# Conformer-style trunk with stick-breaking attention, in split float32r matmuls

A Trainium2 kernel in raw Bass, and a series of changes to it. Each change is traced through the code, then its result is given.

The kernel runs four gated feed-forward blocks, a convolution and spatial-mixing block, and a 16-head attention block over 512 tokens of width 1024, keeping the residual in `x_res`. SP streams weight chunks into the two slots of `stage`; ACT copies each chunk to `w_hi` and DVE subtracts to form `w_lo`, so that `three` can multiply high and low parts on PE. In the attention loop PE projects queries and keys into bank 6, scores heads alternately into banks 0 to 2 and 3 to 5, and sums the attended values in bank 7. ACT computes the log and exponential steps, DVE forms `keep` and splits it and `prob` into high and low parts, and GpSimd masks the diagonals. Counting semaphores such as `w_lo_made`, `proj_scaled`, `keep_made` and `x_added` order the engines.

## The inputs

The reference program's inputs, by name, type and shape:

~~~text
x: float32 [1, 512, 1024]
g_ffn1: float32 [2, 1024]
w_ffn1_gate: float32 [2, 1024, 2816]
w_ffn1_up: float32 [2, 1024, 2816]
w_ffn1_down: float32 [2, 2816, 1024]
g_mix: float32 [2, 1024]
w_in_ab: float32 [1, 1024, 2048]
conv_w: float32 [1, 31, 512]
conv_b: float32 [1, 512]
ln_a_g: float32 [1, 512]
ln_a_b: float32 [1, 512]
ln_v_g: float32 [1, 4, 128]
ln_v_b: float32 [1, 4, 128]
sp_w: float32 [1, 4, 128, 128]
sp_b: float32 [1, 4, 128]
w_out_ab: float32 [1, 1024, 1024]
w_qkv: float32 [1, 1024, 3072]
w_o: float32 [1, 1024, 1024]
g_ffn2: float32 [2, 1024]
w_ffn2_gate: float32 [2, 1024, 2816]
w_ffn2_up: float32 [2, 1024, 2816]
w_ffn2_down: float32 [2, 2816, 1024]
g_final: float32 [1024]
~~~

## The kernel

This version passes the check below. Parts that the changes do not touch are left out, as marked.

~~~python
from contextlib import ExitStack
import concourse.bass as bass
from concourse import mybir
F32 = mybir.dt.float32
F32R = mybir.dt.float32r
ALU = mybir.AluOpType
ACT = mybir.ActivationFunctionType
AX = mybir.AxisListType
P = 128
S = 512
D = 1024
DT = D // P
TT = S // P
FF = 2816
FT = FF // P
HK = FT // 2
CA = 512
CT = CA // P
TAPS = 31
PAD = TAPS - 1
GB = 4
HEADS = 16
DH = 64
EPS = 1e-6
SLOT = 16 * P
FFN_CHUNKS = FT + 2 * DT
CONV_CHUNKS = 12
ATT_CHUNKS = 16
C_FFN = [0, FFN_CHUNKS + CONV_CHUNKS, 2 * FFN_CHUNKS + CONV_CHUNKS,
         3 * FFN_CHUNKS + CONV_CHUNKS + ATT_CHUNKS]
C_CONV = FFN_CHUNKS
C_ATT = 3 * FFN_CHUNKS + CONV_CHUNKS
CHUNKS = 4 * FFN_CHUNKS + CONV_CHUNKS + ATT_CHUNKS
NORM_FFN = [0, 2, 3, 5]
NORM_CONV, NORM_ATT, NORM_FINAL = 1, 4, 6
GAIN_ROW = [0, 2 * DT, 4 * DT, DT, 3 * DT, 5 * DT, 6 * DT]
ROW_LN_G, ROW_LN_B, ROW_CONV_B = 7 * DT, 7 * DT + CT, 7 * DT + 2 * CT
PARAM_ROWS = 7 * DT + 3 * CT
TAPS_AT = [10, 10, 10, 12, 6, 6, 6, 6, 10]
KEY_COLS = [S - P * b for b in range(TT)]
KEY_OFF = [0, 512, 1024, 896]
SCORES = 1280
EXP_LN_SET = 6
def trunk_kernel(nc, x, g_ffn1, w_ffn1_gate, w_ffn1_up, w_ffn1_down, g_mix, w_in_ab, conv_w, conv_b,
# ... lines 45 to 47 left out
    with ctx:
        def sb(name, shape, dt=F32, scope=ctx):
            return scope.enter_context(nc.sbuf_tensor(name, shape, dt))
        def sem(name):
            return ctx.enter_context(nc.semaphore(name))
# ... lines 53 to 71 left out
        ps = ctx.enter_context(nc.psum_tensor("ps", [P, 8, 512], F32))
# ... lines 73 to 101 left out
        with ExitStack() as att_scope:
# ... lines 103 to 106 left out
            qk_lo = sb("qk_lo", [P, 2, 2, S], F32R, att_scope)
            keep = sb("keep", [P, SCORES], scope=att_scope)
            keep_hi = sb("keep_hi", [P, SCORES], F32R, att_scope)
            keep_lo = sb("keep_lo", [P, SCORES], F32R, att_scope)
# ... lines 111 to 184 left out
        scores_summed = sem("scores_summed")
        log1p_made = sem("log1p_made")
        keep_made = sem("keep_made")
        keep_masked = sem("keep_masked")
        keep_hi_made = sem("keep_hi_made")
# ... lines 190 to 212 left out
        def rows_of(w, k0, k1, cols):
            return w.rearrange("(k p) f -> p k f", p=P)[:, k0:k1, cols]
        def three(pe, to, a_hi, a_lo, b_hi, b_lo, start, stop=False):
            pe.matmul(to, a_hi, b_hi, start=start, stop=False, skip_group_check=True)
            pe.matmul(to, a_hi, b_lo, start=False, stop=False, skip_group_check=True)
            return pe.matmul(to, a_lo, b_hi, start=False, stop=stop, skip_group_check=True)
# ... lines 219 to 221 left out
            def free_slot(c):
                sp.wait_ge(w_hi_made, c - 1)
                sp.wait_ge(w_lo_made, c - 1)
            def load(slot, first, second):
                for n, src in enumerate((first, second)):
                    k, cols = src.shape[1], src.shape[2]
                    at = n * first.shape[1] * cols
                    sp.dma_start(stage[:, slot, at:at + k * cols].rearrange("p (k f) -> p k f", k=k),
                                 src).then_inc(w_loaded[slot], 16)
# ... lines 231 to 233 left out
                def pair(f, slot):
                    load(slot, rows_of(w_gate, 0, DT, bass.ds(f * P, P)), rows_of(w_up, 0, DT, bass.ds(f * P, P)))
# ... lines 236 to 249 left out
            def load_cols(c, w, k0, k1, col0, cols):
                free_slot(c)
                mid = (k0 + k1) // 2
                load(c % 2, rows_of(w, k0, mid, slice(col0, col0 + cols)),
                     rows_of(w, mid, k1, slice(col0, col0 + cols)))
            def load_pair(c, w, col_a, col_b):
                free_slot(c)
                load(c % 2, rows_of(w, 0, DT, slice(col_a, col_a + P)), rows_of(w, 0, DT, slice(col_b, col_b + P)))
# ... lines 258 to 290 left out
        def _(pe):
            def sum_squares():
                return pe.matmul(ps[:, 6, :], ones[:, :], ssq[:, :], start=True, stop=True)
            def sum_squares_tok():
                for t in range(TT):
                    mm = pe.matmul(ps[:, 7, t:t + 1], ssq[:, t * P:(t + 1) * P], ones[:, 0:1], start=True, stop=True)
                return mm
            def tile(slot, n):
                return w_hi[:, slot, n * P:(n + 1) * P], w_lo[:, slot, n * P:(n + 1) * P]
            def pair_chunk(slot, banks, norm=None, tok=False, wait_x=None):
                for k in range(DT):
                    if wait_x is not None:
                        pe.wait_ge(xg_lo_made, wait_x * DT + k + 1)
                    for n in range(2):
                        mm = three(pe, ps[:, banks[n], :], *tile(slot, n * DT + k),
                                   xg_hi[:, k, :], xg_lo[:, k, :], start=(k == 0), stop=(k == DT - 1))
                    if norm is not None and k == 5:
                        pe.wait_ge(ssq_added, (norm + 1) * DT)
                        sum_squares().then_inc(ssq_summed, 1)
# ... lines 310 to 312 left out
            def ffn(n):
# ... lines 314 to 322 left out
                with pe.Fori(0, DT // 2) as i:
                    for q in range(2):
                        pe.wait_ge(x_ready, 2 * i + ((norm + 1) * DT + q - 1))
                        for s in range(2):
                            pe.wait_ge(w_lo_made, 4 * i + (c0 + FT + 2 * q + s + 1))
                            for k in range(HK):
                                if s == 1 and k == HK - 1:
                                    pe.wait_ge(hid_lo_made, f0 + FT)
                                elif s == 0 and k == 0:
                                    pe.wait_ge(hid_lo_made, f0 + FT - 1)
                                h = s * HK + k
# ... lines 334 to 336 left out
            def v_chunk(slot, k0, bank0, stop, wait_x=None):
                for k in range(4):
                    if wait_x is not None:
                        pe.wait_ge(xg_lo_made, wait_x * DT + k0 + k + 1)
                    w_h, w_l = w_hi[:, slot, k * 512:(k + 1) * 512], w_lo[:, slot, k * 512:(k + 1) * 512]
                    for t in range(TT):
                        mm = three(pe, ps[:, bank0 + t, :], xg_hi[:, k0 + k, t * P:(t + 1) * P],
                                   xg_lo[:, k0 + k, t * P:(t + 1) * P], w_h, w_l,
                                   start=(k0 + k == 0), stop=(k0 + k == DT - 1))
                return mm
# ... lines 347 to 431 left out
            def project(n):
                slot = (n // 2) % 2
                pe.wait_ge(w_lo_made, c0 + 5 + n // 2)
                if n == 0:
                    pe.wait_ge(v_lo_made, 2 * TT)
                else:
                    pe.wait_ge(proj_scaled, n)
                for k in range(DT):
                    mm = three(pe, ps[:, 6, :], *tile(slot, (n % 2) * DT + k), xg_hi[:, k, :], xg_lo[:, k, :],
                               start=(k == 0), stop=(k == DT - 1))
                mm.then_inc(w_used if n % 2 else proj_summed, 1)
            def zcols(h, b, skip=0):
                at = 3 * (h % 2) * 512 + KEY_OFF[b] + skip * P
                return ps[:, :, :].rearrange("p a c -> p (a c)")[:, at:at + KEY_COLS[b] - skip * P]
            def scores(h):
                j, r0 = h // 2, DH * (h % 2)
                pe.wait_ge(proj_lo_made, 2 * j + 2)
                if h >= 2:
                    pe.wait_ge(prob_made, h - 1)
                for b in range(TT):
                    r = slice(r0, r0 + DH)
                    mm = three(pe, zcols(h, b), qk_hi[r, j % 2, 1, b * P:(b + 1) * P],
                               qk_lo[r, j % 2, 1, b * P:(b + 1) * P], qk_hi[r, j % 2, 0, b * P:S],
                               qk_lo[r, j % 2, 0, b * P:S], start=(b < 3))
                mm.then_inc(scores_summed, 1)
# ... lines 457 to 469 left out
            def attend(h):
                j = h // 2
                pe.wait_ge(prob_lo_made, h + 1)
                if h >= 1:
                    pe.wait_ge(o_copied, h)
                for b in range(TT):
                    off = KEY_OFF[b]
                    cols = slice(off, off + KEY_COLS[b])
                    mm = three(pe, ps[:, 7, b * P:S], v_hi[:, b, j * P:(j + 1) * P], v_lo[:, b, j * P:(j + 1) * P],
                               prob_hi[:, cols], prob_lo[:, cols], start=(b == 0), stop=(b == TT - 1))
                mm.then_inc(att_summed, 1)
# ... lines 481 to 492 left out
            def out_part(q):
                if q:
                    pe.wait_ge(x_added, DT + q)
                else:
                    pe.wait_ge(proj_scaled, HEADS)
                out_tile(q, 6)
            for n in range(3):
                project(n)
            for h in range(HEADS + 2):
                if h < HEADS:
                    scores(h)
                if h >= 13 and h < 17:
                    out_part(2 * (h - 13))
                if 1 <= h <= HEADS:
                    suffix(h - 1)
                if h >= 2:
                    attend(h - 2)
                if h + 3 < HEADS:
                    project(h + 3)
                if h >= 13 and h < 17:
                    out_part(2 * (h - 13) + 1)
            for j in range(DT):
                if j >= 4:
                    pe.wait_ge(x_ready, NORM_FFN[3] * DT + j - 3)
                elif j == 2:
                    pe.wait_ge(x_added, 2 * DT)
                out_tile(DT + j, 4 + j % 4)
# ... lines 520 to 523 left out
            for t in range(TT):
                for half in range(2):
                    n = 2 * t + half
                    for m in range(4):
                        pe.wait_ge(y_fin_made, 4 * half + m + 1)
                        if n == 7 and m == 0:
                            pe.wait_ge(fin_scaled, 1)
                        mm = pe.transpose(ps[:, order[n], m * P:(m + 1) * P],
# ... lines 532 to 534 left out
        def _(act):
            steps = [0]
            def step(ins):
                steps[0] += 1
                ins.then_inc(act_step, 1)
                act.wait_ge(act_step, steps[0])
            def split_hi(c, slot, loads, cols=SLOT):
                act.wait_ge(w_loaded[slot], loads)
                act.wait_ge(w_used, c - 1)
                act.activation(w_hi[:, slot, 0:cols], stage[:, slot, 0:cols], ACT.Copy).then_inc(w_hi_made, 1)
            def split_static(c, cols=SLOT):
                if c < CHUNKS:
                    act.wait_ge(w_loaded[c % 2], 32 * (c // 2 + 1))
                    if c >= 2:
                        act.wait_ge(w_used, c - 1)
                    act.activation(w_hi[:, c % 2, 0:cols], stage[:, c % 2, 0:cols], ACT.Copy).then_inc(w_hi_made, 1)
            def x_tile(n, j, ready):
                act.wait_ge(x_ready, ready)
                act.activation(xg_hi[:, bass.ds(j, 1), :].rearrange("p a s -> p (a s)"),
                               x_res[:, bass.ds(j, 1), :].rearrange("p a s -> p (a s)"), ACT.Copy,
                               scale=params[:, bass.ds(j + GAIN_ROW[n], 1)]).then_inc(xg_hi_made, 1)
            def token_rms(n):
                act.wait_ge(ssq_summed, n + 1)
                act.activation(rms[:, :], ps[:, 6, :], ACT.Sqrt, bias=eps_col[:, 0:1], scale=1.0 / D).then_inc(rms_made, 1)
            def token_rms_tok(n):
                act.wait_ge(tok_summed, n)
                act.activation(tok_rms[:, :], ps[:, 7, 0:TT], ACT.Sqrt, bias=eps_col[:, 0:1],
                               scale=1.0 / D).then_inc(tok_rms_made, 1)
            def hidden(f, count, s):
                act.wait_ge(gate_scaled, count)
                act.activation(gate[:, s, :], gate[:, s, :], ACT.Silu).then_inc(silu_made, 1)
                act.wait_ge(gated, count)
                act.activation(hid_hi[:, bass.ds(f, 1), :].rearrange("p a s -> p (a s)"), up[:, s, :],
                               ACT.Copy).then_inc(hid_hi_made, 1)
# ... lines 569 to 599 left out
            def final_tile(j, ready):
                act.wait_ge(ssq_added, ready)
                act.activation(x_res[:, bass.ds(j, 1), :].rearrange("p a s -> p (a s)"),
                               x_res[:, bass.ds(j, 1), :].rearrange("p a s -> p (a s)"), ACT.Copy,
                               scale=params[:, bass.ds(j + GAIN_ROW[NORM_FINAL], 1)]).then_inc(y_fin_made, 1)
# ... lines 605 to 616 left out
            c0 = C_CONV
            for i in range(CT):
                split_static(c0 + i + 1)
                if i == 0:
                    token_rms(NORM_CONV)
                    token_rms_tok(1)
                act.wait_ge(a_gate_scaled, i + 1)
                act.activation(g_buf[:, 0, :], g_buf[:, 0, :], ACT.Sigmoid).then_inc(a_sigmoid, 1)
            split_static(c0 + 5)
            split_static(c0 + 6)
            for t in range(TT):
                act.wait_ge(v_centred, t + 1)
                act.activation(u[:, t, :], v_cen[:, t].rearrange("p g c -> p (g c)"), ACT.Square).then_inc(v_squared, 1)
            split_static(c0 + 7)
            act.wait_ge(v_stat_made, 1)
            act.activation(v_stat[:, :, :], v_stat[:, :, :], ACT.Sqrt, bias=eps_col[:, 0:1], scale=1.0 / P).then_inc(v_std_made, 1)
            split_static(c0 + 8)
            for t in range(TT):
                act.wait_ge(v_normed, t + 1)
                act.activation(v_n_hi[:, t, :], v_cen[:, t].rearrange("p g c -> p (g c)"), ACT.Copy).then_inc(v_n_hi_made, 1)
            for g in range(GB):
                act.wait_ge(b_made, g + 1)
                act.activation(ab_hi[:, CT + g, :], u[:, g, :], ACT.Copy).then_inc(b_hi_made, 1)
            split_static(c0 + 9)
            split_static(c0 + 10)
            split_static(c0 + 11)
            for i in range(CT):
                act.wait_ge(y_centred, i + 1)
                act.activation(v_cen[:, i].rearrange("p g c -> p (g c)"), y[:, i, :], ACT.Square).then_inc(y_squared, 1)
            act.wait_ge(y_var_sum, 1)
            act.activation(rms[:, :], ps[:, 5, :], ACT.Sqrt, bias=eps_col[:, 0:1], scale=1.0 / CA).then_inc(y_std_made, 1)
            for i in range(CT):
                act.wait_ge(y_normed, i + 1)
                act.activation(y[:, i, :], y[:, i, :], ACT.Silu, scale=params[:, ROW_LN_G + i:ROW_LN_G + i + 1],
                               bias=params[:, ROW_LN_B + i:ROW_LN_B + i + 1]).then_inc(a_silu, 1)
                act.wait_ge(a_silu, i + 1)
                act.activation(ab_hi[:, i, :], y[:, i, :], ACT.Copy).then_inc(a_hi_made, 1)
            for j in range(4):
                x_tile(2, j, 2 * DT + j + 1)
            split_static(c0 + 12)
            for j in range(4, DT):
                x_tile(2, j, 2 * DT + j + 1)
            ffn(1)
            ffn(2)
            c0 = C_ATT
            for n in range(4):
                split_static(c0 + n + 1)
                if n == 0:
                    token_rms(NORM_ATT)
                    token_rms_tok(2)
                if n % 2:
                    half = n // 2
                    act.wait_ge(tok_rinv_made, 2)
                    act.wait_ge(w_used, c0 + n + 1)
                    for t in range(TT):
                        act.activation(v_hi[:, t, half * 512:(half + 1) * 512], ps[:, 4 * half + t, :], ACT.Copy,
                                       scale=tok_rinv[:, t:t + 1]).then_inc(v_hi_made, 1)
            def split_proj(n):
                act.wait_ge(proj_scaled, n + 1)
                act.activation(qk_hi[:, (n // 2) % 2, n % 2, :], qk_f[:, :], ACT.Copy).then_inc(proj_hi_made, 1)
            def zall(h):
                at = 3 * (h % 2) * 512
                return ps[:, :, :].rearrange("p a c -> p (a c)")[:, at:at + SCORES]
            def split_out(j):
                act.wait_ge(o_copied, 2 * j + 2)
                act.activation(v_hi[:, :, j * P:(j + 1) * P], o_att[:, j, :].rearrange("p (t c) -> p t c", t=TT),
                               ACT.Copy).then_inc(o_hi_made, 1)
            act.add_instruction(mybir.InstLoadActFuncSet(
                name=nc.get_next_instruction_name(), engine=mybir.EngineType.Activation, act_func_set_id=EXP_LN_SET))
            split_proj(0)
            split_proj(1)
            split_static(c0 + 5)
            for h in range(HEADS + 2):
                if h + 2 < HEADS:
                    split_proj(h + 2)
                if h < HEADS:
                    act.wait_ge(scores_summed, h + 1)
                    if h >= 1:
                        act.wait_ge(keep_lo_made, h)
                    step(act.activation(keep[:, :], zall(h), ACT.Abs))
                    step(act.activation(keep[:, :], keep[:, :], ACT.Exp, scale=-1.0))
                    act.activation(keep[:, :], keep[:, :], ACT.Ln, bias=1.0).then_inc(log1p_made, 1)
                if 1 <= h <= HEADS:
                    act.wait_ge(suffix_summed, h)
                    if h >= 2:
                        act.wait_ge(prob_lo_made, h - 1)
                    act.activation(prob[:, :], zall(h - 1), ACT.Exp).then_inc(prob_made, 1)
                if h >= 2:
                    act.wait_ge(att_summed, h - 1)
                    r = slice(DH * (h % 2), DH * (h % 2) + DH)
                    act.activation(o_att[r, (h - 2) // 2, :], ps[r, 7, :], ACT.Copy).then_inc(o_copied, 1)
                if h % 2 == 0 and h <= 14 or h == 15:
                    split_static(c0 + 6 + (h + 1) // 2)
                if h >= 3 and h % 2:
                    split_out((h - 3) // 2)
            for j in range(DT):
                if j % 4 == 0:
                    split_static(c0 + 15 + j // 4)
                x_tile(5, j, 5 * DT + j + 1)
            ffn(3)
            token_rms_tok(3)
            for n in range(1, 8, 2):
                act.wait_ge(tok_rinv_made, 3)
                act.wait_ge(fin_turned, n + 1)
                t, half = n // 2, n % 2
                act.wait_ge(fin_scaled, n)
                act.activation(out_tok[:, t, half * 512:(half + 1) * 512], ps[:, [0, 1, 2, 3, 4, 5, 6, 0][n], :], ACT.Copy,
                               scale=tok_rinv[:, t:t + 1]).then_inc(fin_scaled, 1)
        @block.vector
        def _(dve):
            steps = [0]
            def step(ins):
                steps[0] += 1
                ins.then_inc(dve_step, 1)
                dve.wait_ge(dve_step, steps[0])
                return ins
            def split_lo(c, slot, cols=SLOT):
                dve.wait_ge(w_hi_made, c + 1)
                dve.tensor_tensor(w_lo[:, slot, 0:cols], stage[:, slot, 0:cols],
                                  w_hi[:, slot, 0:cols].bitcast(F32), ALU.subtract).then_inc(w_lo_made, 1)
            def split_static(c, cols=SLOT):
                if c < CHUNKS:
                    split_lo(c, c % 2, cols)
            def x_low(n, j, made):
                dve.wait_ge(xg_hi_made, made)
                dve.scalar_tensor_tensor(xg_lo[:, bass.ds(j, 1), :].rearrange("p a s -> p (a s)"),
                                         x_res[:, bass.ds(j, 1), :].rearrange("p a s -> p (a s)"),
                                         params[:, bass.ds(j + GAIN_ROW[n], 1)],
                                         xg_hi[:, bass.ds(j, 1), :].rearrange("p a s -> p (a s)").bitcast(F32),
                                         ALU.mult, ALU.subtract).then_inc(xg_lo_made, 1)
            def add_to_x(j, bank, factor, done):
                xj = x_res[:, bass.ds(j, 1), :].rearrange("p a s -> p (a s)")
                dve.scalar_tensor_tensor(xj, ps[:, bank, :], factor, xj, ALU.mult, ALU.add).then_inc(done, 1)
            def invert_rms(n):
                dve.wait_ge(rms_made, n + 1)
                dve.reciprocal(rinv[:, :], rms[:, :]).then_inc(rinv_made, 1)
                dve.wait_ge(rinv_made, n + 1)
            def invert_rms_tok(n):
                dve.wait_ge(tok_rms_made, n)
                dve.reciprocal(tok_rinv[:, :], tok_rms[:, :]).then_inc(tok_rinv_made, 1)
                dve.wait_ge(tok_rinv_made, n)
            def hidden(c_used, count, prev, s):
                dve.wait_ge(w_used, c_used)
                if prev is not None:
                    dve.wait_ge(hid_lo_made, prev)
                dve.tensor_tensor(gate[:, s, :], ps[:, 2 * s, :], rinv[:, :], ALU.mult).then_inc(gate_scaled, 1)
                dve.tensor_tensor(up[:, s, :], ps[:, 2 * s + 1, :], rinv[:, :], ALU.mult).then_inc(up_scaled, 1)
                dve.wait_ge(silu_made, count)
                dve.wait_ge(up_scaled, count)
                dve.tensor_tensor(up[:, s, :], gate[:, s, :], up[:, s, :], ALU.mult).then_inc(gated, 1)
            def ffn(n):
                c0, f0, norm = C_FFN[n], n * FT, NORM_FFN[n]
                split_static(c0 + 1)
                invert_rms(norm)
                hidden(c0 + 1, f0 + 1, None, 0)
                split_static(c0 + 2)
                hidden(c0 + 2, f0 + 2, None, 1)
                with dve.Fori(1, FT // 2 - 1) as i:
                    for s in range(2):
                        split_lo(2 * i + (c0 + s + 1), 1 - s)
                        hidden(2 * i + (c0 + s + 1), 2 * i + (f0 + s + 1), 2 * i + (f0 + s - 1), s)
                split_static(c0 + FT - 1)
                hidden(c0 + FT - 1, f0 + FT - 1, f0 + FT - 3, 0)
                split_static(c0 + FT, HK * P)
                hidden(c0 + FT, f0 + FT, f0 + FT - 2, 1)
                last = n == 3
                a = (norm + 1) * DT
                def down(j, q, next_cols):
                    split_lo(2 * j + (c0 + FT + 1), 1, HK * P)
                    if next_cols is not None:
                        split_lo(2 * j + (c0 + FT + 2), 0, next_cols)
                    dve.wait_ge(w_used, 2 * j + (c0 + FT + 2))
                    add_to_x(j, 4 + q, 0.5, x_ready)
                    if not last:
                        x_low(norm + 1, j, j + (a + 1))
# ... lines 792 to 811 left out
            def convolve(n, *tiles):
                for _ in range(n):
# ... lines 814 to 817 left out
                    if k:
                        dve.wait_ge(dve_step, last[i])
                        ins = dve.scalar_tensor_tensor(yi, seen, w, yi, ALU.mult, ALU.add)
                    else:
                        ins = dve.tensor_scalar(yi, seen, w, params[:, ROW_CONV_B + i:ROW_CONV_B + i + 1],
                                                ALU.mult, ALU.add)
                    taken[i] += 1
                    if taken[i] == TAPS:
# ... lines 826 to 830 left out
            def gate_pair(i):
                dve.wait_ge(w_used, c0 + i + 1)
                dve.tensor_tensor(g_buf[:, 0, :], ps[:, 2 * (i % 2) + 1, :], rinv[:, :], ALU.mult).then_inc(a_gate_scaled, 1)
                dve.tensor_tensor(g_buf[:, 1, :], ps[:, 2 * (i % 2), :], rinv[:, :], ALU.mult).then_inc(a_val_scaled, 1)
                dve.wait_ge(a_val_scaled, i + 1)
                dve.wait_ge(a_sigmoid, i + 1)
                step(dve.tensor_tensor(a_pad[:, i, PAD:PAD + S], g_buf[:, 0, :], g_buf[:, 1, :], ALU.mult))
            def scale_u(g):
                dve.tensor_tensor(u[:, g, :], ps[:, g, :], rinv[:, :], ALU.mult).then_inc(u_scaled, 1)
# ... lines 840 to 860 left out
            for t in range(TT):
                raw = ps[:, 4 + t, :].rearrange("p (g c) -> p g c", g=GB)
                step(dve.tensor_reduce(v_mean[:, t, :], raw, AX.X, ALU.add))
                dve.scalar_tensor_tensor(v_cen[:, t], v_mean[:, t, :].unsqueeze(2).to_broadcast([P, GB, P]), -1.0 / P,
                                         raw, ALU.mult, ALU.add).then_inc(v_centred, 1)
            split_static(c0 + 7)
            for t in range(TT):
                dve.wait_ge(v_squared, t + 1)
                ins = dve.tensor_reduce(v_stat[:, t, :], u[:, t, :].rearrange("p (g c) -> p g c", g=GB), AX.X, ALU.add)
            step(ins)
            dve.tensor_tensor(v_stat[:, :, :], v_stat[:, :, :], rinv2[:, :].unsqueeze(2).to_broadcast([P, TT, GB]),
# ... lines 872 to 875 left out
            dve.tensor_tensor(v_rstd[:, :, :], v_rstd[:, :, :], tok_rinv[:, :].unsqueeze(2).to_broadcast([P, TT, GB]),
                              ALU.mult).then_inc(v_rstd_made, 1)
            convolve(TAPS_AT[5], 0, 1, 2, 3)
            dve.wait_ge(w_used, c0 + 7)
            scale_u(0)
            scale_u(1)
            split_static(c0 + 8)
            for t in range(TT):
                dve.wait_ge(v_n_hi_made, t + 1)
                dve.tensor_tensor(v_n_lo[:, t, :], v_cen[:, t].rearrange("p g c -> p (g c)"),
                                  v_n_hi[:, t, :].bitcast(F32), ALU.subtract).then_inc(v_n_lo_made, 1)
            convolve(TAPS_AT[6], 0, 1, 2, 3)
            dve.wait_ge(w_used, c0 + 8)
            scale_u(2)
            scale_u(3)
            dve.wait_ge(u_scaled, GB)
            convolve(TAPS_AT[7], 0, 1, 2, 3)
            for g in range(GB):
                dve.wait_ge(mixed, g + 1)
                step(dve.tensor_tensor(v_cen[:, g].rearrange("p g c -> p (g c)").rearrange("p (t c) -> p t c", t=TT),
                                       ps[:, 4 + g, :].rearrange("p (t c) -> p t c", t=TT),
                                       sp_bias[:, g, :].unsqueeze(1).to_broadcast([P, TT, P]), ALU.add))
                dve.tensor_tensor(u[:, g, :], u[:, g, :], v_cen[:, g].rearrange("p g c -> p (g c)"),
                                  ALU.mult).then_inc(b_made, 1)
            split_static(c0 + 9)
            convolve(TAPS_AT[8], 0, 1, 2, 3)
            def add_b(lo, hi):
                for j in range(lo, hi):
                    if j % 4 == 0:
                        dve.wait_ge(w_used, c0 + 9 + j // 4)
                    xj = x_res[:, j, :]
                    dve.tensor_tensor(xj, ps[:, j % 4, :], xj, ALU.add).then_inc(x_added, 1)
            add_b(0, 4)
            split_static(c0 + 10)
            convolve(TAPS * CT - sum(taken), 0, 1, 2, 3)
            add_b(4, 8)
            split_static(c0 + 11)
            dve.wait_ge(y_mean_sum, 1)
            for i in range(CT):
                dve.scalar_tensor_tensor(y[:, i, :], ps[:, 4, :], -1.0 / CA, y[:, i, :], ALU.mult,
                                         ALU.add).then_inc(y_centred, 1)
            dve.wait_ge(y_std_made, 1)
            step(dve.reciprocal(g_buf[:, 1, :], rms[:, :]))
            for i in range(CT):
                dve.wait_ge(y_squared, CT)
                dve.tensor_tensor(y[:, i, :], y[:, i, :], g_buf[:, 1, :], ALU.mult).then_inc(y_normed, 1)
            for i in range(CT):
                dve.wait_ge(a_hi_made, i + 1)
                dve.tensor_tensor(ab_lo[:, i, :], y[:, i, :], ab_hi[:, i, :].bitcast(F32), ALU.subtract).then_inc(a_lo_made, 1)
            dve.wait_ge(x_added, DT)
            for j in range(DT):
                if j == 4:
                    split_static(c0 + 12)
                dve.wait_ge(w_used, c0 + 11 + j // 4)
                add_to_x(j, 4 + j % 4, 1.0, x_ready)
                x_low(2, j, 2 * DT + j + 1)
            ffn(1)
            ffn(2)
            c0 = C_ATT
            for n in range(4):
                split_static(c0 + n + 1)
                if n == 0:
                    invert_rms(NORM_ATT)
                    invert_rms_tok(2)
                if n % 2:
                    half = n // 2
                    for t in range(TT):
                        dve.wait_ge(v_hi_made, 4 * half + t + 1)
                        cols = slice(half * 512, (half + 1) * 512)
                        dve.scalar_tensor_tensor(v_lo[:, t, cols], ps[:, 4 * half + t, :], tok_rinv[:, t:t + 1],
                                                 v_hi[:, t, cols].bitcast(F32), ALU.mult,
                                                 ALU.subtract).then_inc(v_lo_made, 1)
            def split_proj(n):
                if n % 2:
                    dve.wait_ge(w_used, c0 + 5 + n // 2)
                else:
                    dve.wait_ge(proj_summed, n // 2 + 1)
                dve.scalar_tensor_tensor(qk_f[:, :], ps[:, 6, :], 1.0 if n % 2 else DH ** -0.5, rinv[:, :],
                                         ALU.mult, ALU.mult).then_inc(proj_scaled, 1)
                dve.wait_ge(proj_scaled, n + 1)
                dve.wait_ge(proj_hi_made, n + 1)
                dve.tensor_tensor(qk_lo[:, (n // 2) % 2, n % 2, :], qk_f[:, :],
                                  qk_hi[:, (n // 2) % 2, n % 2, :].bitcast(F32), ALU.subtract).then_inc(proj_lo_made, 1)
                dve.wait_ge(proj_lo_made, n + 1)
            def zall(h):
                at = 3 * (h % 2) * 512
                return ps[:, :, :].rearrange("p a c -> p (a c)")[:, at:at + SCORES]
            def split_out(j):
                dve.wait_ge(o_hi_made, j + 1)
                cols = slice(j * P, (j + 1) * P)
                dve.tensor_tensor(v_lo[:, :, cols], o_att[:, j, :].rearrange("p (t c) -> p t c", t=TT),
                                  v_hi[:, :, cols].bitcast(F32), ALU.subtract).then_inc(o_lo_made, 1)
            def add_part(q):
                if q % 4 == 3:
                    dve.wait_ge(w_used, c0 + 13 + q // 4)
                else:
                    dve.wait_ge(o_part_summed, q + 1 - q // 4)
                add_to_x(q, 6, 1.0, x_added)
            split_proj(0)
            split_proj(1)
            split_static(c0 + 5)
            for h in range(HEADS + 2):
                if h + 2 < HEADS:
                    split_proj(h + 2)
                if 13 <= h < 17:
                    add_part(2 * (h - 13))
                if h < HEADS:
                    dve.wait_ge(log1p_made, h + 1)
                    dve.scalar_tensor_tensor(keep[:, :], zall(h), 0.0, keep[:, :], ALU.max, ALU.add).then_inc(keep_made, 1)
                    dve.wait_ge(keep_masked, h + 1)
                    if h >= 1:
                        dve.wait_ge(suffix_summed, h)
                    dve.tensor_copy(keep_hi[:, :], keep[:, :]).then_inc(keep_hi_made, 1)
                    dve.wait_ge(keep_hi_made, h + 1)
                    dve.tensor_tensor(keep_lo[:, :], keep[:, :], keep_hi[:, :].bitcast(F32),
                                      ALU.subtract).then_inc(keep_lo_made, 1)
                if 1 <= h <= HEADS:
                    dve.wait_ge(prob_masked, h)
                    if h >= 2:
                        dve.wait_ge(att_summed, h - 1)
                    dve.tensor_copy(prob_hi[:, :], prob[:, :]).then_inc(prob_hi_made, 1)
                    dve.wait_ge(prob_hi_made, h)
                    dve.tensor_tensor(prob_lo[:, :], prob[:, :], prob_hi[:, :].bitcast(F32),
                                      ALU.subtract).then_inc(prob_lo_made, 1)
                if h % 2 == 0 and h <= 14 or h == 15:
                    split_static(c0 + 6 + (h + 1) // 2)
                if h >= 3 and h % 2:
                    split_out((h - 3) // 2)
                if 13 <= h < 17:
                    add_part(2 * (h - 13) + 1)
            for j in range(DT):
                if j % 4 == 0:
                    split_static(c0 + 15 + j // 4)
                if j == 0:
                    dve.wait_ge(x_added, 2 * DT)
                if j % 4 == 3:
                    dve.wait_ge(w_used, c0 + 15 + j // 4)
                else:
                    dve.wait_ge(o_half_summed, j + 1 - j // 4)
                add_to_x(j, 4 + j % 4, 1.0, x_ready)
                x_low(5, j, 5 * DT + j + 1)
            ffn(3)
            invert_rms_tok(3)
            for n in range(0, 8, 2):
                dve.wait_ge(fin_turned, n + 1)
                t, half = n // 2, n % 2
                if n:
                    dve.wait_ge(fin_scaled, n)
                dve.tensor_scalar(out_tok[:, t, half * 512:(half + 1) * 512], ps[:, [0, 1, 2, 3, 4, 5, 6, 0][n], :],
                                  tok_rinv[:, t:t + 1], None, ALU.mult).then_inc(fin_scaled, 1)
        @block.gpsimd
        def _(pool):
            steps = [0]
            def step(ins):
                steps[0] += 1
                ins.then_inc(pool_step, 1)
                pool.wait_ge(pool_step, steps[0])
            def clear_ssq(n):
                if n:
                    if n - 1 in (NORM_CONV, NORM_ATT):
                        pool.wait_ge(tok_summed, 1 if n - 1 == NORM_CONV else 2)
                    pool.wait_ge(ssq_summed, n)
                pool.memset(ssq[:, :], 0.0).then_inc(ssq_cleared, 1)
                pool.wait_ge(ssq_cleared, n + 1)
            def square_tile(j, count):
                pool.wait_ge(x_ready, count)
                xj = x_res[:, bass.ds(j, 1), :].rearrange("p a s -> p (a s)")
                pool.tensor_tensor(sq[:, :], xj, xj, ALU.mult).then_inc(sq_made, 1)
                pool.wait_ge(sq_made, count)
                pool.tensor_tensor(ssq[:, :], ssq[:, :], sq[:, :], ALU.add).then_inc(ssq_added, 1)
                pool.wait_ge(ssq_added, count)
            def ffn(n):
                f0, norm = n * FT, NORM_FFN[n]
                with pool.Fori(0, FT // 2) as i:
                    for s in range(2):
                        pool.wait_ge(hid_hi_made, 2 * i + (f0 + s + 1))
                        pool.tensor_tensor(hid_lo[:, bass.ds(2 * i + s, 1), :].rearrange("p a s -> p (a s)"),
                                           up[:, s, :], hid_hi[:, bass.ds(2 * i + s, 1), :].rearrange(
                                               "p a s -> p (a s)").bitcast(F32), ALU.subtract).then_inc(hid_lo_made, 1)
                clear_ssq(norm + 1)
                with pool.Fori(0, DT) as j:
                    square_tile(j, j + ((norm + 1) * DT + 1))
            def mask_diagonals(of, compare, count_sem):
                for b in range(TT):
                    at = KEY_OFF[b]
                    ins = pool.affine_select(out=of[:, at:at + P], in_=of[:, at:at + P], compare_op=compare, fill=0.0,
                                             base=0, pattern=[[1, P]], channel_multiplier=-1)
                ins.then_inc(count_sem, 1)
            step(pool.memset(ident[:, :], 0.0))
            pool.affine_select(out=ident[:, :], in_=ident[:, :], compare_op=ALU.not_equal, fill=1.0, base=0,
                               pattern=[[-1, P]], channel_multiplier=1).then_inc(consts_made, 1)
            pool.memset(ones[:, :], 1.0)
            pool.memset(eps_col[:, :], EPS)
            step(pool.memset(neg_ones[:, :].bitcast(F32), -1.0))
            pool.affine_select(out=neg_tri[:, :], in_=neg_ones[:, :].bitcast(F32), compare_op=ALU.is_ge, fill=0.0, base=0,
                               pattern=[[-1, P]], channel_multiplier=1).then_inc(consts_made, 1)
            clear_ssq(0)
            for j in range(DT):
                square_tile(j, j + 1)
            ffn(0)
            pool.wait_ge(turned_out, 2)
            for g in range(GB):
# ... lines 1078 to 1082 left out
            for t in range(TT):
# ... lines 1084 to 1089 left out
                step(pool.tensor_tensor(vt, vt, lnv_g[:, :], ALU.mult))
                pool.tensor_tensor(vt, vt, lnv_b[:, :], ALU.add).then_inc(v_normed, 1)
            for g in range(GB):
                pool.wait_ge(b_hi_made, g + 1)
                pool.tensor_tensor(ab_lo[:, CT + g, :], u[:, g, :], ab_hi[:, CT + g, :].bitcast(F32),
                                   ALU.subtract).then_inc(b_lo_made, 1)
            pool.wait_ge(conv_made, 2)
            step(pool.tensor_tensor(sq[:, :], y[:, 0, :], y[:, 1, :], ALU.add))
            pool.wait_ge(conv_made, 3)
            step(pool.tensor_tensor(sq[:, :], sq[:, :], y[:, 2, :], ALU.add))
            pool.wait_ge(conv_made, 4)
            pool.tensor_tensor(sq[:, :], sq[:, :], y[:, 3, :], ALU.add).then_inc(ysum_made, 1)
            ysq = [v_cen[:, i].rearrange("p g c -> p (g c)") for i in range(CT)]
            pool.wait_ge(y_squared, 2)
            step(pool.tensor_tensor(sq[:, :], ysq[0], ysq[1], ALU.add))
            pool.wait_ge(y_squared, 3)
            step(pool.tensor_tensor(sq[:, :], sq[:, :], ysq[2], ALU.add))
            pool.wait_ge(y_squared, 4)
            pool.tensor_tensor(sq[:, :], sq[:, :], ysq[3], ALU.add).then_inc(ysq_sum_made, 1)
            clear_ssq(2)
            for j in range(DT):
                square_tile(j, 2 * DT + j + 1)
            ffn(1)
            ffn(2)
            for h in range(HEADS + 1):
                if h < HEADS:
                    pool.wait_ge(keep_made, h + 1)
                    mask_diagonals(keep, ALU.is_gt, keep_masked)
                if h >= 1:
                    pool.wait_ge(prob_made, h)
# ... lines 1120 to 1124 left out
_INS = ["x", "g_ffn1", "w_ffn1_gate", "w_ffn1_up", "w_ffn1_down", "g_mix", "w_in_ab", "conv_w", "conv_b", "ln_a_g",
        "ln_a_b", "ln_v_g", "ln_v_b", "sp_w", "sp_b", "w_out_ab", "w_qkv", "w_o", "g_ffn2", "w_ffn2_gate",
        "w_ffn2_up", "w_ffn2_down", "g_final"]
_OUT = ((1, S, D), "float32")
def kernel(**inputs):
# ... lines 1130 to 1135 left out
    for name in _INS:
        a = _np.ascontiguousarray(inputs[name])
        arrays[f"in_{name}_dram"] = a
        args.append(nc.dram_tensor(f"in_{name}_dram", a.shape, _mybir.dt.from_np(a.dtype), kind="ExternalInput").ap())
    shape, dtype = _OUT
    args.append(nc.dram_tensor("out_0_dram", shape, _mybir.dt.from_np(_np.dtype(dtype)), kind="ExternalOutput").ap())
# ... lines 1142 to 1145 left out
~~~

## The check

Each version is built for the chip and then run in the instruction-level simulator with its race detector on. The run must end, and the outputs must be finite and agree with the reference within bounds. A version can fail by a data race (a PSUM bank conflict among them), a semaphore race, a deadlock, NaN or inf, wrong values, a read of memory that it has not written, or a refusal by the build. The simulator fills memory that was never written with NaN and refuses most reads of bytes that still belong to an earlier tile.

## Change 1, to the kernel above

~~~diff
--- before.py
+++ after.py
@@ -686,9 +686,8 @@
             split_proj(0)
             split_proj(1)
             split_static(c0 + 5)
+            split_static(c0 + 6)
             for h in range(HEADS + 2):
-                if h + 2 < HEADS:
-                    split_proj(h + 2)
                 if h < HEADS:
                     act.wait_ge(scores_summed, h + 1)
                     if h >= 1:
@@ -701,14 +700,18 @@
                     if h >= 2:
                         act.wait_ge(prob_lo_made, h - 1)
                     act.activation(prob[:, :], zall(h - 1), ACT.Exp).then_inc(prob_made, 1)
+                if h + 2 < HEADS:
+                    split_proj(h + 2)
                 if h >= 2:
                     act.wait_ge(att_summed, h - 1)
                     r = slice(DH * (h % 2), DH * (h % 2) + DH)
                     act.activation(o_att[r, (h - 2) // 2, :], ps[r, 7, :], ACT.Copy).then_inc(o_copied, 1)
-                if h % 2 == 0 and h <= 14 or h == 15:
-                    split_static(c0 + 6 + (h + 1) // 2)
                 if h >= 3 and h % 2:
                     split_out((h - 3) // 2)
+                if h % 2 and h <= 13:
+                    split_static(c0 + 6 + (h + 1) // 2)
+                elif h == 15:
+                    split_static(c0 + 14)
             for j in range(DT):
                 if j % 4 == 0:
                     split_static(c0 + 15 + j // 4)
@@ -945,13 +948,14 @@
                         dve.scalar_tensor_tensor(v_lo[:, t, cols], ps[:, 4 * half + t, :], tok_rinv[:, t:t + 1],
                                                  v_hi[:, t, cols].bitcast(F32), ALU.mult,
                                                  ALU.subtract).then_inc(v_lo_made, 1)
-            def split_proj(n):
+            def scale_proj(n):
                 if n % 2:
                     dve.wait_ge(w_used, c0 + 5 + n // 2)
                 else:
                     dve.wait_ge(proj_summed, n // 2 + 1)
                 dve.scalar_tensor_tensor(qk_f[:, :], ps[:, 6, :], 1.0 if n % 2 else DH ** -0.5, rinv[:, :],
                                          ALU.mult, ALU.mult).then_inc(proj_scaled, 1)
+            def proj_low(n):
                 dve.wait_ge(proj_scaled, n + 1)
                 dve.wait_ge(proj_hi_made, n + 1)
                 dve.tensor_tensor(qk_lo[:, (n // 2) % 2, n % 2, :], qk_f[:, :],
@@ -971,17 +975,27 @@
                 else:
                     dve.wait_ge(o_part_summed, q + 1 - q // 4)
                 add_to_x(q, 6, 1.0, x_added)
-            split_proj(0)
-            split_proj(1)
+            for n in range(2):
+                scale_proj(n)
+                proj_low(n)
             split_static(c0 + 5)
             for h in range(HEADS + 2):
                 if h + 2 < HEADS:
-                    split_proj(h + 2)
+                    scale_proj(h + 2)
+                if h >= 14:
+                    add_part(2 * (h - 14) + 1)
+                if h % 2 == 0 and h <= 14:
+                    split_static(c0 + 6 + h // 2)
+                elif h == 16:
+                    split_static(c0 + 14)
+                if h < HEADS:
+                    dve.wait_ge(log1p_made, h + 1)
+                    dve.scalar_tensor_tensor(keep[:, :], zall(h), 0.0, keep[:, :], ALU.max, ALU.add).then_inc(keep_made, 1)
+                    if h + 2 < HEADS:
+                        proj_low(h + 2)
                 if 13 <= h < 17:
                     add_part(2 * (h - 13))
                 if h < HEADS:
-                    dve.wait_ge(log1p_made, h + 1)
-                    dve.scalar_tensor_tensor(keep[:, :], zall(h), 0.0, keep[:, :], ALU.max, ALU.add).then_inc(keep_made, 1)
                     dve.wait_ge(keep_masked, h + 1)
                     if h >= 1:
                         dve.wait_ge(suffix_summed, h)
@@ -997,12 +1011,8 @@
                     dve.wait_ge(prob_hi_made, h)
                     dve.tensor_tensor(prob_lo[:, :], prob[:, :], prob_hi[:, :].bitcast(F32),
                                       ALU.subtract).then_inc(prob_lo_made, 1)
-                if h % 2 == 0 and h <= 14 or h == 15:
-                    split_static(c0 + 6 + (h + 1) // 2)
                 if h >= 3 and h % 2:
                     split_out((h - 3) // 2)
-                if 13 <= h < 17:
-                    add_part(2 * (h - 13) + 1)
             for j in range(DT):
                 if j % 4 == 0:
                     split_static(c0 + 15 + j // 4)
~~~

In the attention loop, the change moves ACT's `split_proj` and weight splits, divides the DVE's `split_proj` into `scale_proj` and `proj_low` around the `keep` update, and moves its `split_static` and odd `add_part` calls. Two things are to be checked: whether every wait among PE, ACT and DVE in the new order is met by work issued ahead of it, and whether `qk_f` stays intact until `proj_low` reads it.

PE issues `project(h + 2)` at the end of trip h - 1 (ahead of the loop for h = 0), so DVE's `scale_proj(h + 2)` heading trip h has its count coming. The `keep` update needs only `log1p_made`, raised early in ACT's trip. `proj_low(h + 2)` needs ACT's `split_proj(h + 2)`, which follows a wait for `suffix_summed` h and, from trip 2, one for `prob_lo_made` h - 1; PE issues `suffix(h - 1)` in trip h, and DVE finished that head's `keep_lo`, and brought `prob_lo_made` to h - 1, in trip h - 1. For even g, `scores(g)` needs `proj_lo_made` g + 2, raised in DVE trip g - 1 or, for g = 0, ahead of the loop. Chunk `c0 + 6 + h // 2` was copied by ACT before the loop or in trip h - 1. `add_part(1)`, heading trip 14, follows `out_part(1)` of PE trip 13 and brings `x_added` to 10, which `out_part(2)` awaits. Each of these waits points backwards.

Between `scale_proj(n)` and `proj_low(n)` DVE writes at most `w_lo` and `keep`. The next `qk_f` write is `scale_proj(n + 1)`, which stands after `proj_low(n)` in DVE's order. By then `proj_low(n)` has waited for `proj_hi_made` n + 1, covering ACT's read, and for `proj_lo_made` n + 1, covering its own.

Verdict: it passes the check.

Result: the version passed the check.

## Change 2, on top of change 1

~~~diff
--- before.py
+++ after.py
@@ -686,8 +686,9 @@
             split_proj(0)
             split_proj(1)
             split_static(c0 + 5)
-            split_static(c0 + 6)
             for h in range(HEADS + 2):
+                if h + 2 < HEADS:
+                    split_proj(h + 2)
                 if h < HEADS:
                     act.wait_ge(scores_summed, h + 1)
                     if h >= 1:
@@ -700,18 +701,14 @@
                     if h >= 2:
                         act.wait_ge(prob_lo_made, h - 1)
                     act.activation(prob[:, :], zall(h - 1), ACT.Exp).then_inc(prob_made, 1)
-                if h + 2 < HEADS:
-                    split_proj(h + 2)
                 if h >= 2:
                     act.wait_ge(att_summed, h - 1)
                     r = slice(DH * (h % 2), DH * (h % 2) + DH)
                     act.activation(o_att[r, (h - 2) // 2, :], ps[r, 7, :], ACT.Copy).then_inc(o_copied, 1)
+                if h % 2 == 0 and h <= 14 or h == 15:
+                    split_static(c0 + 6 + (h + 1) // 2)
                 if h >= 3 and h % 2:
                     split_out((h - 3) // 2)
-                if h % 2 and h <= 13:
-                    split_static(c0 + 6 + (h + 1) // 2)
-                elif h == 15:
-                    split_static(c0 + 14)
             for j in range(DT):
                 if j % 4 == 0:
                     split_static(c0 + 15 + j // 4)
@@ -996,6 +993,8 @@
                 if 13 <= h < 17:
                     add_part(2 * (h - 13))
                 if h < HEADS:
+                    dve.wait_ge(log1p_made, h + 1)
+                    dve.scalar_tensor_tensor(keep[:, :], zall(h), 0.0, keep[:, :], ALU.max, ALU.add).then_inc(keep_made, 1)
                     dve.wait_ge(keep_masked, h + 1)
                     if h >= 1:
                         dve.wait_ge(suffix_summed, h)
@@ -1011,8 +1010,12 @@
                     dve.wait_ge(prob_hi_made, h)
                     dve.tensor_tensor(prob_lo[:, :], prob[:, :], prob_hi[:, :].bitcast(F32),
                                       ALU.subtract).then_inc(prob_lo_made, 1)
+                if h % 2 == 0 and h <= 14 or h == 15:
+                    split_static(c0 + 6 + (h + 1) // 2)
                 if h >= 3 and h % 2:
                     split_out((h - 3) // 2)
+                if 13 <= h < 17:
+                    add_part(2 * (h - 13) + 1)
             for j in range(DT):
                 if j % 4 == 0:
                     split_static(c0 + 15 + j // 4)
~~~

The change restores ACT's earlier placement of `split_proj` and `split_static`, and inserts a `keep` update, a `split_static` call and an odd `add_part` call later in the DVE loop, keeping those already there. Two things are to be checked: whether `keep` holds the intended sum for each head when `keep_made` releases the mask, and whether `w_lo_made` and `x_added` advance once per chunk and tile.

In trip 0 DVE waits for `log1p_made` 1, adds the positive part of `zall(0)` to `keep`, and raises `keep_made` to 1. That releases GpSimd, whose `mask_diagonals` reads and writes four 128-column blocks of `keep`. DVE then runs `proj_low(2)`, which waits on `proj_scaled`, ACT's `proj_hi_made` and its own `proj_lo_made`. Next stands the inserted update: its `log1p_made` 1 is already met, and it reads and writes all 1280 columns. `dve.wait_ge(keep_masked, h + 1)` comes only after it, so nothing orders this read behind GpSimd's writes. The data race is here, in head 0. Even without the overlap, the positive part would be added twice.

The counts are wrong too. Chunk `c0 + 6`, which is 132, is subtracted at the head of trip 0 and again at its end, so `w_lo_made` reaches 134 with only 133 chunks made. `add_part(1)` runs at the end of trip 13 and again at the head of trip 14, raising `x_added` twice for one tile. Both faults come after the second `keep` update in DVE's order, so the `keep` race is met first.

Verdict: it fails with a data race.

Result: the version failed with a data race.

~~~text
RaceCondition: Single-core race (core 0)
READ(keep) without proper synchronization with prior op WRITE(keep) which is Pool instruction #191, but this READ is only synchronized with Pool instructions through #190.
Prior Instruction I-7540 :  PL TensorScalarAffineSelect wait:S[keep_made]>=1 out=[dt.float32@keep_set:[[1280, 128], [1, 128]]] in=[R[Pool_zero], dt.float32@keep_set:[[1280, 128], [1, 128]]] base=0 pattern=[[1, 128]] channel_multiplier=-1 compare_op=AluOpType.is_gt fill_value=nan 
[cut]
~~~

## Change 3, on top of change 1

~~~diff
--- before.py
+++ after.py
@@ -1011,8 +1011,12 @@
                     dve.wait_ge(prob_hi_made, h)
                     dve.tensor_tensor(prob_lo[:, :], prob[:, :], prob_hi[:, :].bitcast(F32),
                                       ALU.subtract).then_inc(prob_lo_made, 1)
+                if h % 2 == 0 and h <= 14 or h == 15:
+                    split_static(c0 + 6 + (h + 1) // 2)
                 if h >= 3 and h % 2:
                     split_out((h - 3) // 2)
+                if 13 <= h < 17:
+                    add_part(2 * (h - 13) + 1)
             for j in range(DT):
                 if j % 4 == 0:
                     split_static(c0 + 15 + j // 4)
~~~

The change inserts a conditional `split_static` call before `split_out` and an odd `add_part` call after it in the DVE's head loop, keeping the calls near the loop's start. Two things are to be checked: whether `w_lo_made` rises exactly once per weight chunk, so PE's waits match finished `w_lo` slots, and whether each output tile in bank 6 is added to `x_res` exactly once.

With `c0` at 126, the head of trip 0 runs `split_static(c0 + 6)`: DVE waits for `w_hi_made` 133, subtracts from `stage` slot 0 and raises `w_lo_made` to 133. That count tells SP the slot is free. For chunk 134 `free_slot` asks for 133 on `w_hi_made` and on `w_lo_made`, and `load` then writes slot 134 % 2, which is 0 again.

At the end of the same trip the inserted condition holds, since h = 0 is even, and `c0 + 6 + (h + 1) // 2` is again chunk 132. This second subtract waits only for `w_hi_made` 133, long reached, and reads `stage` slot 0 while the transfer for chunk 134 may be writing it. ACT's wait behind that 133 covered slot 0's loads up to chunk 132 and no later one. The data race is on `stage`; the result could mix one chunk's weights with another's `w_hi`.

The tiles repeat as well. `add_part(1)` runs at the end of trip 13 and at the head of trip 14, and tiles 3, 5 and 7 likewise, so bank 6 is added twice. That lies thirteen trips later, so the `stage` read fails first.

Verdict: it fails with a data race.

Result: the version failed with a data race.

~~~text
RaceCondition: Single-core race (core 0)
READ(stage) without proper synchronization with prior op WRITE(stage) that updates w_loaded0 to 2160, but this READ only waited on w_loaded0 >= 2144. The prior op is SDMA packets on HWDGE queue of SP (qSPDynamicHW) engines 0,1,2,3,4,5,6,7,8,9,10,11,12,13,14,15 (#276 on engine 0).
Prior Instruction I-371 :  SP DMACopy wait:S[w_lo_made]>=133 out=[dt.float32@stage_set:[[4096, 128], [128, 8], [1, 128]]] in=[dt.float32@in_w_qkv_dram_set+512:[[3072, 128], [393216, 8], [1, 128]]] queue=qSPDynamicHW mode=Copy oob_is_err=True cce_op=AluOpType.bypass single_packet=False ant_dge_precooked=True  update:S[w_loaded0]+=16
[cut]
~~~
